# A change to a kernel

A Trainium2 kernel in raw Bass. Each change is traced through the code before it is run; then its result is given, and at the end why.

## The inputs

From the reference program:

~~~python
D_MODEL = 2048
BATCH = 1
SEQ = 256
DEPTH = 1
CONV_WIDTH = D_MODEL // 2
CONV_K = 3
HEAD_DIM = 128
ATTN_WIDTH = D_MODEL // 2
N_HEADS = ATTN_WIDTH // HEAD_DIM
D_FF = 4 * D_MODEL
BLOCK_Q = 128
EPS = 1e-6
SPLIT_SIZES = (CONV_WIDTH, CONV_WIDTH, CONV_WIDTH,
               ATTN_WIDTH, ATTN_WIDTH, ATTN_WIDTH,
               N_HEADS, D_MODEL, D_MODEL)
IN_COLS = sum(SPLIT_SIZES)
SPLIT_POINTS = tuple(int(v) for v in np.cumsum(SPLIT_SIZES)[:-1])
MIX_WIDTH = D_MODEL
ATTN_WIDTH_2 = MIX_WIDTH // 2
ATTN_HEADS = ATTN_WIDTH_2 // HEAD_DIM
POOL_WIDTH = MIX_WIDTH - ATTN_WIDTH_2
POOL_WINDOWS = (2, 4, 8, 16)
POOL_GROUPS = len(POOL_WINDOWS)
POOL_GROUP_WIDTH = POOL_WIDTH // POOL_GROUPS
IN_WIDTH = 3 * ATTN_WIDTH_2 + POOL_WIDTH
MOBA_BLOCK = 256
MOBA_TOPK = 3
Q_CHUNK = 64
REL_BUCKETS = 32
REL_MAX_DIST = 1024
D_FF_2 = 256 * ((8 * D_MODEL // 3 + 255) // 256)
CONV_WIDTH_2 = 3
NEG = -1e30
_drawn_inputs = setup_inputs
def setup_inputs(seed=0):
    out = dict(first_inputs(seed))
    for name, value in second_inputs(seed + 1).items():
        if name != "x":
            out[name + "_2"] = value
    return out
def setup_inputs(seed=0):
    import zlib
    import numpy as np
    out = dict(_drawn_inputs(seed))
    spreads = {}
    factors = {'b_gate': 8.0,
     'g_mlp': 3.001,
     'attn_norm_g_2': 4.535,
     'q_norm_g_2': 8.0,
     'k_norm_g_2': 8.0,
     'ffn_norm_g_2': 4.358,
     'conv_b_2': 8.0}
    for name, (base, spread) in spreads.items():
        noise = np.random.default_rng([zlib.crc32(name.encode()), seed]).standard_normal(out[name].shape)
        drawn = base * np.exp(spread * noise) if base else spread * noise
        out[name] = __import__('jax').numpy.asarray(drawn.astype(out[name].dtype))
    for name, factor in factors.items():
        out[name] = (out[name] * factor).astype(out[name].dtype)
    return out
~~~

## The kernel

This version passes the check below. Parts that the changes do not touch are left out, as marked.

~~~python
import concourse.bass as bass
from concourse import mybir
from contextlib import ExitStack
from dataclasses import dataclass, field
P = 128
T = 256
D = 2048
NKC = D // P
CW = 1024
FF2 = 5632
FT = FF2 // P
EPS = 1e-6
SCALE = 128.0 ** -0.5
NR = 5
NS = 5
# ... lines 16 to 18 left out
UNIT = 1024
SEVEN = {"ff": (2, 4), "down8": (4, 5), "down6": (3,)}
X_ENDS = (256, 512, 1024, 1536, 2048)
X_PIECE = (0, 1, 2, 2, 3, 3, 4, 4)
C_ID, C_J, C_TRI, C_ONE, C_M, C_IC = 0, 128, 256, 384, 512, 768
# ... lines 24 to 42 left out
    def wait_ge(self, sem, value):
        if self.seen.get(id(sem), 0) < value:
            self.seen[id(sem)] = value
            self.eng.wait_ge(sem, value)
    def made(self, signal=None, key=None):
        signal = signal or self.step
        signal.n += 1
        if key is not None:
            signal.value[key] = signal.n
        self.now = signal.sem, signal.n
        return signal.sem, 1
class Nothing:
    def then_inc(self, sem, value):
        return self
class Counting:
    def wait_ge(self, sem, value):
        return None
# ... lines 60 to 71 left out
class Item:
# ... lines 73 to 85 left out
    def end(self):
# ... lines 87 to 99 left out
class Plan:
    def __init__(self, io):
        self.io, self.units, self.ents, self.made, self.ent_of = io, [], [], {}, {}
# ... lines 103 to 105 left out
        key = (w.tensor.name, w.offset, row0, tuple(kcs), col0, ncols)
        if key not in self.made:
# ... lines 108 to 192 left out
    def second_half(self):
# ... lines 194 to 223 left out
        self.put("up gate", ("gate", 0), self.wide(up, 0, ALLK, 0), ("X", "ff2"), args={"g": 0},
                 mid={2: [("turn x", "ff2", 3)], 4: [("columns", "r4", "wo", 4)]})
        for si, (g0, g1) in enumerate(SEGS):
            for g in range(g0, g1):
                self.put("up val", ("val", g), self.wide(up, 0, ALLK, FF2 + 512 * g), ("X", "ff2"),
                         mid={1: [("spread", "r4")]} if g == 0 else {},
                         args={"g": g, "c0": 4 * (g - g0), "name": f"down{2 * (g1 - g0)}", "u": ("down", si)})
                if g + 1 < FT // 4:
                    self.put("up gate", ("gate", g + 1), self.wide(up, 0, ALLK, 512 * (g + 1)), ("X", "ff2"),
# ... lines 233 to 237 left out
def build(nc, io):
    f32, f32r = mybir.dt.float32, mybir.dt.float32r
    ALU, AF, AX = mybir.AluOpType, mybir.ActivationFunctionType, mybir.AxisListType.X
    add, sub, mul, mx = ALU.add, ALU.subtract, ALU.mult, ALU.max
    ctx = ExitStack()
    with ctx:
        def sb(name, shape, dt=f32, c=ctx):
# ... lines 245 to 261 stand in the diff
        NC = sb("NC", [P, 64])
        SQ = sb("SQ", [P, 512])
        ER = sb("ER", [8, 384])
        with ExitStack() as c:
            Q1 = sb("Q1", [P, 8, T], c=c)
# ... lines 267 to 270 left out
            LF2 = sb("LF2", [P, 2, 40], c=c)
            FTR = sb("FTR", [16, T], c=c)
        with ExitStack() as c:
            sb("QKpad", [P, 4096], c=c)
            OH = sb("OH", [32, 512], c=c)
            RELT = sb("RELT", [32, 8], c=c)
            VR = sb("VR", [P, 4, P], c=c)
        with ExitStack() as c:
            sb("SQpad", [P, 2048], c=c)
            SQA = sb("SQA", [P, 4, T], c=c)
            SQB = sb("SQB", [P, 4, T], c=c)
        MHL = sb("MHL", [P, NKC, 2 * T], f32r)
        with ExitStack() as c:
            AXH = sb("AXH", [P, 2, 4, P], f32r, c=c)
            AXL = sb("AXL", [P, 2, 4, P], f32r, c=c)
            AS = sb("AS", [P, 4, P], c=c)
            EV = sb("EV", [P, 2, 512], c=c)
            sb("QK2pad", [P, 4096 - 1536 - 2048], c=c)
            GF = sb("GF", [P, D], c=c)
        with ExitStack() as c:
            Q2 = sb("Q2", [P, 8, T], c=c)
            K2 = sb("K2", [P, 8, T], c=c)
            V2 = sb("V2", [P, 2, 1024], c=c)
# ... lines 294 to 299 stand in the diff
        TQ = TB[:].rearrange("p a b -> p (a b)")[:, 0:1024].rearrange("p (a b) -> p a b", a=4)
        ERD = nc.dram_tensor("er_scratch", [P, 8, 384], f32).ap()
        ID = CONST[:, C_ID:C_ID + P]
        DG = SQ[:, 0:2 * P].rearrange("p (b n) -> p b n", b=2)
        ZERO = SQ[:, 2 * P:3 * P]
        ONE = CONST[:, C_ONE:C_ONE + P]
# ... lines 306 to 309 left out
        SUMS = {"first": NC[:, 0:8], "mix": NC[:, 0:8], "wo": NC[:, 0:8], "end": NC[:, 0:8], "end gain": NC[:, 8:16]}
        MS, MS2, TMP = NC[:, 16:18], NC[:, 18:20], NC[:, 20:22]
        R = {n: NC[:, 24 + 2 * i:26 + 2 * i] for i, n in enumerate(("r1", "r2", "rf", "r3", "r4"))}
        GAIN = {"mix": G_MIX, "mlp": G_MLP, "at2": G_AT2, "ff2": G_FF2}
        BUF = {"X": XHL, "M": MHL, "A": AHL, "C": CHL}
        QKV = {("q", 0): (Q1, 0), ("q", 1): (Q1, 4), ("k", 0): (K1, 0), ("k", 1): (K1, 4)}
        ATT = {1: (V1, AHL), 2: (V2, MHL)}
        s_raw = [sem(f"s_raw{i}") for i in range(NR)]
# ... lines 318 to 320 left out
        s_out = [sem("s_out0"), sem("s_out1")]
        all_signals = []
        def signals(names):
            made = [Signal(sem("s_" + n)) for n in names.split()]
            all_signals.extend(made)
            return made
        used, used_half, gm_up, vec_up, rel_up, turned, spread_up, logf_up, run_up, scores, probs_up, mix_up, norm_up = (
            signals("used used_half gm_up vec_up rel_up turned spread_up logf_up run_up scores probs_up mix_up norm_up"))
        hi, x_hi, part_hi, sum_hi, copied, squared, root, gate, tap, exps, probs, placed, softplus, cr_hi, pair1, rooted, act_step = (
            signals("hi x_hi part_hi sum_hi copied squared root gate tap exps probs placed softplus cr_hi pair1 rooted act_step"))
        lo, t_made, x_lo, summed, summing, left, evacuated, scaled, multiplied, tapped, mean, column, diagonal, row = (
            signals("lo t_made x_lo summed summing left evacuated scaled multiplied tapped mean column diagonal row"))
        zero_made, gm_in, lf_zero, logit, run_in, row_in, shifted, normed, norm_left, mixed, masked, most, stored, pool_in, dve_step = (
            signals("zero_made gm_in lf_zero logit run_in row_in shifted normed norm_left mixed masked most stored pool_in dve_step"))
        plan = Plan(io)
        plan.first_half()
        plan.second_half()
        units, ents, items = plan.units, plan.ents, plan.items
        def landed(u):
            return s_raw[u % NR], 16 * (u // NR + 1)
        def raw_view(u):
            _, per, n = units[u]
            return RAW[:, u % NR, 0:per * n].rearrange("p (k n) -> p k n", k=per)
        def wview(buf, e):
            what, u = ents[e]
            _, per, n = units[u] if what != "b22" else (None, 1, 512)
            return buf[:, e % NS, 0:per * n].rearrange("p (k n) -> p k n", k=per)
        def paired(e):
            return WH[:, e % NS, 0:NKC * 16].rearrange("p (k n) -> p k n", k=NKC)
        def pieces(e):
            what, u = ents[e]
            n = units[u][1] * units[u][2]
            raw, high, low = RAW[:, u % NR, 0:n], WH[:, e % NS, 0:n], WL[:, e % NS, 0:n]
# ... lines 354 to 404 left out
        item_of = {it.key: it for it in items}
# ... lines 406 to 410 left out
        def sync(e):
            own = Own(e, None)
            waiting = list(small)
            for i, (src, _, _) in enumerate(units):
                if i < NR:
                    c0 = X_ENDS[i - 1] if i else 0
                    e.dma_start(XT[:, :, c0:X_ENDS[i]], xd[:, :, c0:X_ENDS[i]]).then_inc(s_x[i], 16)
# ... lines 418 to 420 left out
                e.dma_start(raw_view(i), src).then_inc(s_raw[i % NR], 16)
                if i % ER_STEP == 0 and 2 <= i // ER_STEP < 18:
                    r = slice(8 * (i // ER_STEP - 2), 8 * (i // ER_STEP - 1))
                    own.wait_ge(*row_in["er"])
# ... lines 425 to 430 left out
                if i == BIAS_AFTER:
                    own.wait_ge(s_er, er_all)
                    own.wait_ge(*used[branches_end])
# ... lines 434 to 437 left out
            for g in range(2):
                for half in range(2):
                    own.wait_ge(*stored[g, half, 1])
# ... lines 441 to 444 left out
        def tensor(e):
            own = Own(e, None)
            mm, transpose = e.matmul, e.transpose
# ... lines 448 to 452 left out
            def zeros(n):
                for i in range(n):
                    mm(PS[:, 6, 0:P], ZERO, ZERO, start=True, stop=True)
            def first(s, u):
                bank = 4 + u % 4
                own.wait_ge(s_x[X_PIECE[u]], 16)
                if u == 3:
                    own.wait_ge(*gm_in["gm"])
                if u >= 4:
# ... lines 462 to 469 stand in the diff
            def vec(s):
                b = take(s)
                own.wait_ge(s_const, 16)
                own.wait_ge(s_vr, all_rows)
                for g, n in enumerate((122, 120, 128, 128)):
                    t = transpose(PS[:, b, g * P:g * P + n], VR[0:n, g, :], ID[0:n, 0:n])
                t.then_inc(*own.made(vec_up, "vec"))
                free[s] = row_in, "vec"
            def rel(s):
                b = take(s)
                own.wait_ge(s_rel, rel_all)
                mm(PS[0:8, b, 0:384], RELT[:], OH[:, 0:384], start=True, stop=True).then_inc(*own.made(rel_up, "rel"))
                free[s] = row_in, "er"
            def spread(s, key):
                b = take(s)
                own.wait_ge(*diagonal[key])
                for tb in range(2):
                    t = mm(PS[:, b, tb * P:(tb + 1) * P], ONE, DG[:, tb, :], start=True, stop=True)
                t.then_inc(*own.made(spread_up, key))
                free[s] = row, key
            def log_f(s):
                b = take(s)
                own.wait_ge(*evacuated["f"])
                own.wait_ge(*lf_zero["lf"])
# ... lines 494 to 497 left out
            def running(s):
                b = take(s)
                own.wait_ge(*logit["lf"])
# ... lines 501 to 504 left out
                mm(PS[0:40, b + 1, P:T], LF2[:, 1, :], TRI, start=False, stop=True).then_inc(*own.made(run_up, "run"))
                free[s] = row_in, "cr"
            def score(s, block, h):
                b = take(s)
                if block == 1:
                    own.wait_ge(*evacuated["q", h])
                    own.wait_ge(*evacuated["k", h])
                    own.wait_ge(*row_in["cr"])
                    for i in range(4):
                        mm(PS[:, b + i, 0:384], SEL[:, 4 * h + i, :], CR[:], start=True, stop=False)
                else:
                    own.wait_ge(*normed["Q", h])
                    own.wait_ge(*normed["K", h])
                q, k = (Q1, K1) if block == 1 else (Q2, K2)
                for i in range(4):
                    H = 4 * h + i
# ... lines 521 to 524 left out
            def turn(s, block, h):
                b = take(s)
                own.wait_ge(*normed["P", block, h])
                for i in range(4):
                    for dst, src in ((0, 256), (128, 0), (256, 128)):
                        t = transpose(PS[:, b + i, dst:dst + P], PB[:, i, src:src + P], ID)
                t.then_inc(*own.made(probs_up, (block, h)))
                free[s] = probs, (block, h)
            def mix(s, block, h):
                vv, _ = ATT[block]
                b = take(s)
                own.wait_ge(*probs[block, h])
                own.wait_ge(*placed["v" if block == 1 else "V", h])
                for i in range(4):
                    c = (4 * h + i) * P
                    mm(PS[:, b + i, 0:T], vv[:, 0, c:c + P], PT[:, i, 0:T], start=True, stop=False)
                    t = mm(PS[:, b + i, P:T], vv[:, 1, c:c + P], PT[:, i, T:384], start=False, stop=True)
                t.then_inc(*own.made(mix_up, (block, h)))
                free[s] = mixed, (block, h)
            def turn_x(s, of, g):
                b = take(s)
                s_piece, key = piece(of, g)
                own.wait_ge(*s_piece[key])
# ... lines 548 to 554 stand in the diff
                sq = SQA if key[0] == "Q" else SQB
                b = take(s)
                own.wait_ge(*squared[key])
                for h in range(4):
                    t = mm(PS[:, b + h // 2, (h % 2) * T:(h % 2 + 1) * T], ONE, sq[:, h, :], start=True, stop=True)
                t.then_inc(*own.made(norm_up, key))
                free[s] = norm_left, key
            def pooled(s, it):
                features(it)
            small_products = {"first": first, "vec": vec, "rel": rel, "spread": spread, "log f": log_f, "running": running,
                              "scores": score, "turn": turn, "mix": mix, "turn x": turn_x, "head norm": head_norm,
                              "pooled": pooled}
            def between(it, n):
# ... lines 568 to 570 left out
            def features(it):
                b, x = take(it.side), BUF[it.src[0]]
                for n, p in enumerate(it.parts):
                    own.wait_ge(*lo[p.ent])
                    h, l = wview(WH, p.ent), wview(WL, p.ent)
# ... lines 576 to 585 left out
                    t.then_inc(*own.made(used, p.ent))
                    between(it, n)
                free[it.side] = left, it.key
            def gates(it):
                b, (p,) = take(it.side), it.parts
                own.wait_ge(*lo[p.ent])
                for kc in p.kcs:
                    t = mm(PS[0:16, b, :], paired(p.ent)[:, kc, :], XHL[:, kc, :], start=kc == 0, stop=kc == NKC - 1)
                t.then_inc(*own.made(used, p.ent))
                free[it.side] = evacuated, "f"
            def tokens(it):
                b, x = take(it.side), BUF[it.src[0]]
                for i, p in enumerate(it.parts):
                    own.wait_ge(*lo[p.ent])
# ... lines 600 to 607 left out
                    t.then_inc(*own.made(used, p.ent))
# ... lines 609 to 614 left out
            def group(it):
                b, x = take(it.side), MHL
                sevens = [n for n, st in enumerate(it.steps) if st.seven]
                for n, st in enumerate(it.steps):
# ... lines 619 to 621 left out
                    if not st.seven:
                        end = n == len(it.steps) - 1
                        for half, ent in enumerate(st.ents):
                            own.wait_ge(*lo[ent])
# ... lines 626 to 637 left out
                            t.then_inc(*own.made(used, ent))
# ... lines 639 to 642 left out
                    own.wait_ge(*summed[it.args["u"], i])
# ... lines 644 to 646 left out
                    for ent, work in zip(st.ents, (((bp, a11, 0, o, c), (b, a12, 1, False, False)),
# ... lines 648 to 650 left out
                        own.wait_ge(*lo[ent])
# ... lines 652 to 654 left out
                        t.then_inc(*own.made(used, ent))
# ... lines 656 to 659 left out
            own.wait_ge(*zero_made["zero"])
# ... lines 661 to 663 left out
            transpose(PS[:, 7, 0:16], VR[0:16, 0, :], ID[0:16, 0:16]).then_inc(*own.made(gm_up, "gm"))
# ... lines 665 to 698 left out
        def scalar(e):
# ... lines 700 to 705 left out
            def chain():
                if own.now:
                    own.wait_ge(*own.now)
            def split_to(last):
                while at["split"] <= min(last, len(ents) - 1):
# ... lines 711 to 713 left out
                    if what in ("t13", "t24"):
                        own.wait_ge(*t_made[u])
                    else:
                        own.wait_ge(*landed(u + (what == "b22")))
                    if i >= NS:
                        own.wait_ge(*used[i - NS])
                    act(high, raw, AF.Copy).then_inc(*own.made(hi, i))
# ... lines 721 to 759 left out
            def fold(it):
# ... lines 761 to 765 left out
                e.copy(TA[:], wide_ps(it, T, 2 * T)).then_inc(*own.made(copied, it.key))
# ... lines 767 to 772 left out
            def split_product(dst, c0, key, made_by):
                chain()
                own.wait_ge(*made_by[key])
                act(dst[:, c0:c0 + 4, 0:T], TA[:], AF.Copy).then_inc(*own.made(part_hi, key))
# ... lines 777 to 782 left out
            def log_f():
                chain()
                own.wait_ge(*logit["ab"])
# ... lines 786 to 789 left out
                act(AB, AB, AF.Ln, bias=ONE[:, 0:1]).then_inc(*own.made(softplus, "lf"))
                e.preload_act_table_set(LN_EXP)
                yield from nothing(2)
            def running():
                own.wait_ge(*run_up["run"])
                b = 4 * (item_of["cc", 0].side ^ 1)
                for c, n in ((0, T), (T, P)):
                    act(CR[:, c:c + n], PS[0:40, b + 1, 0:n], AF.Copy, scale=-1.0).then_inc(
                        *(own.made(cr_hi, "cr") if c else own.made()))
                yield
            def value(it):
                half = it.args["half"]
                dst, rc = (V1, "r1") if it.key[0] == "v" else (V2, "r3")
                own.wait_ge(*used[it.end])
                own.wait_ge(*column[rc])
                for tb in range(2):
                    act(dst[:, tb, 512 * half:512 * half + 512], PS[:, 4 * it.side + tb, :], AF.Copy,
                        scale=R[rc][:, tb:tb + 1]).then_inc(*(own.made(placed, it.key) if tb else own.made()))
                yield
            def softmax(block, h):
                yield from nothing(2)
                own.wait_ge(*most[block, h])
# ... lines 812 to 818 left out
            def turn(s, block, h):
# ... lines 820 to 823 left out
                e.copy(PT[:], PS[:, 4 * s:4 * s + 4, 0:384]).then_inc(*own.made(probs, (block, h)))
                yield
            def mix(s, block, h):
# ... lines 827 to 829 left out
                act(dst[:, 4 * h:4 * h + 4, 0:T], PS[:, 4 * s:4 * s + 4, 0:T], AF.Copy).then_inc(
                    *own.made(part_hi, ("mix", block, h)))
                yield
            def taps(dst, key, t0, up):
                own.wait_ge(*multiplied[key])
                for i in range(4):
# ... lines 836 to 841 left out
                    t.then_inc(*(own.made(tap, key) if i == 3 else own.made()))
# ... lines 843 to 857 left out
            def gates(it):
# ... lines 859 to 861 left out
                own.wait_ge(*scaled[it.key])
# ... lines 863 to 883 left out
            def residual(it):
                yield
                own.wait_ge(*evacuated[it.key])
                squares(it.args["sums"], it.args["g"], 512)
                yield
            def sums_x(it):
                u = it.args["u"]
                for i, pair in enumerate(SEVEN[it.args["name"]]):
                    if pair // 2 == it.args["c0"] // 4:
                        chain()
                        own.wait_ge(*summing[u, i])
                        if i in sum_used:
                            own.wait_ge(*used[sum_used[i]])
                        act(AXH[:, i], AS[:], AF.Copy).then_inc(*own.made(sum_hi, (u, i)))
# ... lines 898 to 908 left out
            def sevens(it, ent):
                own.wait_ge(*used[ent])
                if free["EV"]:
                    own.wait_ge(*left[free["EV"]])
                chain()
                e.copy(EV[:, 0, :], PS[:, 4 * (it.side ^ 1), :]).then_inc(*own.made(pair1, it.key))
                free["EV"] = it.key
                yield from nothing(4)
            def final_rest(key, gs):
                for g in gs:
                    own.wait_ge(*evacuated[key if len(gs) == 1 else ("final", g)])
                    squares("end", g, 512)
                    yield
                    yield
                    own.wait_ge(*multiplied["gain", g])
                    squares("end gain", g, 512)
# ... lines 925 to 928 left out
            def final(it):
                yield
                yield from final_rest(it.key, (it.args["g"],))
            def qk(it):
                yield from fold(it)
                free["TA"] = evacuated, it.key
                yield
                sq, c0 = SQA if it.key[0] == "Q" else SQB, it.args["c0"]
                chain()
                own.wait_ge(*evacuated[it.key])
                if c0:
                    own.wait_ge(*norm_up[it.key[0], 0])
                act(sq[:], (Q2 if it.key[0] == "Q" else K2)[:, c0:c0 + 4, :], AF.Square).then_inc(
                    *own.made(squared, it.key))
                yield
            def head_norm(s, key):
                ps = PS[:, 4 * s:4 * s + 2, :]
                r, tmp = (x.rearrange("p (a h) t -> p a (h t)", a=2) for x in (TA[:], TQ))
                chain()
                own.wait_ge(*norm_up[key])
                own.wait_ge(*shifted["eps"])
# ... lines 950 to 956 left out
                act(tmp, r, AF.Square).then_inc(*own.made(rooted, key))
                free["TA"] = normed, key
                yield from nothing(4)
            def pool(it):
                yield from fold(it)
                chain()
                own.wait_ge(*multiplied[it.key])
                e.copy(TA[:], TC[:, :, 16:272]).then_inc(*own.made(tap, it.key))
# ... lines 965 to 968 left out
            def pooled(it):
                yield from fold(it)
                i = it.args["i"]
                own.wait_ge(*left[it.key])
                for j in range(4):
                    c = P_SC + 4 * i + j
                    act(MHL[:, 8 + 4 * i + j, 0:T], TA[:, j, :], AF.Copy, scale=VEC[:, c:c + 1]).then_inc(
# ... lines 976 to 978 left out
            def up_gate(it):
# ... lines 980 to 983 left out
                own.wait_ge(*tapped[it.key])
                act(TA[:], TB[:, :, 0:T], AF.Sigmoid).then_inc(*own.made(gate, it.key))
# ... lines 986 to 996 left out
            def out(it):
                g = it.args["g"]
                for half in range(2):
                    own.wait_ge(*stored[g, half, 0])
# ... lines 1001 to 1006 left out
            def parts(it):
                for n, p in enumerate(it.parts):
# ... lines 1009 to 1012 left out
                    for what, *args in it.mid.get(n, ()):
# ... lines 1014 to 1020 left out
                        elif what == "columns 2":
                            work.later(columns2())
                        elif what == "log f":
                            work.later(log_f())
                        elif what == "running":
                            work.later(running())
                        elif what == "scores":
                            work.later(softmax(*args))
                        elif what == "turn":
                            work.later(turn(s, *args))
                        elif what == "mix":
                            work.later(mix(s, *args))
                        elif what == "turn x":
                            work.later(turn_x(s, *args))
                        elif what == "head norm":
                            work.later(head_norm(s, *args))
                        elif what == "pooled":
                            parts(args[0])
                            work.flush()
                            g = pooled(args[0])
                            next(g)
                            work.later(g)
            free["EV"] = None
            e.dma_start(CONST[:, 0:P], io["const"][:, 0:P]).then_inc(s_id, 16)
            e.dma_start(VR[0:16, 0, :], rows(io["g_mix"])).then_inc(s_gm, 16)
            e.preload_act_table_set(LN_EXP)
            split_to(0)
            first(0)
            first(1)
            for it in items:
                if it.kind == "f":
                    split_to(it.end)
                    split_to(it.end + AHEAD)
                elif it.steps:
                    sevens_of = [st for st in it.steps if st.seven]
                    for st in it.steps:
# ... lines 1057 to 1062 left out
                        if st.seven:
                            sum_used[sevens_of.index(st)] = st.ents[-1]
# ... lines 1065 to 1079 left out
        def vector(e):
# ... lines 1081 to 1084 left out
            def chain():
                own.wait_ge(*own.now)
            def sums13(u):
# ... lines 1088 to 1091 left out
                if b > a:
                    tt(T13.rearrange("p (h n) -> p h n", h=2), RAW[:, b, :].rearrange("p (h n) -> p h n", h=2),
                       RAW[:, a:a + 2, 0:512], sub).then_inc(*own.made())
                else:
                    tt(T13[:, 0:512], RAW[:, b, 0:512], RAW[:, a, 0:512], sub).then_inc(*own.made())
                    chain()
                    tt(T13[:, 512:1024], RAW[:, b, 512:1024], RAW[:, b, 0:512], sub).then_inc(*own.made())
            def sums24(u):
                a, b = u % NR, (u + 1) % NR
                chain()
                tt(T24[:, 0:512], RAW[:, b, 512:1024], T13[:, 0:512], sub).then_inc(*own.made())
                chain()
                tt(T24[:, 512:1024], RAW[:, a, 512:1024], T24[:, 0:512], sub).then_inc(*own.made(t_made, u))
            def split_to(last):
                while at["split"] <= min(last, len(ents) - 1):
# ... lines 1107 to 1109 left out
                    own.wait_ge(*hi[i])
                    tt(low, raw, high.bitcast(f32), sub).then_inc(*own.made(lo, i))
# ... lines 1112 to 1116 left out
            def split_bank(of, c, ps):
                own.wait_ge(*x_hi[of, c])
                for i in range(2):
                    g = GAIN[of] + c + i
                    stt(XHL[:, c + i, T:2 * T], ps[:, T * i:T * i + T], VEC[:, g:g + 1], XHL[:, c + i, 0:T].bitcast(f32),
                        mul, sub).then_inc(*own.made(x_lo, (of, c + i)))
# ... lines 1123 to 1126 left out
            def vec(s):
                b = 4 * s
                for c0, c1 in ((16, 122), (128, 248), (256, 512)):
                    chain()
                    own.wait_ge(*vec_up["vec"])
                    e.tensor_copy(VEC[:, c0:c1], PS[:, b, c0:c1]).then_inc(*own.made(row_in, "vec"))
            def rel(s):
                chain()
                own.wait_ge(*rel_up["rel"])
                e.tensor_copy(ER[:], PS[0:8, 4 * s, 0:384]).then_inc(*own.made(row_in, "er"))
            def mean_square(dst, of, k, eps, key):
                chain()
                own.wait_ge(*squared[of, k - 1])
                e.tensor_reduce(dst, SUMS[of].rearrange("p (b g) -> p b g", b=2)[:, :, 0:k], AX, add).then_inc(*own.made())
                chain()
                ts(dst, dst, 1.0 / D, eps, mul, add).then_inc(*own.made(mean, key))
            def newton(dst, ms, key):
                chain()
                own.wait_ge(*root[key])
# ... lines 1146 to 1153 left out
                tt(dst, dst, TMP, mul).then_inc(*own.made(column, key))
            def diagonals(key):
# ... lines 1156 to 1158 left out
                for tb in range(2):
                    chain()
                    ts(DG[:, tb, :], ID, R[key][:, tb:tb + 1], None, mul).then_inc(*own.made(diagonal, key))
# ... lines 1162 to 1166 left out
            def columns2():
# ... lines 1168 to 1174 left out
                ts(MS2, MS2, EPS, None, add).then_inc(*own.made(mean, "r3"))
# ... lines 1176 to 1178 left out
                tt(R["r3"], R["r3"], R["rf"], mul).then_inc(*own.made(column, "r3"))
                diagonals("r3")
                yield
            def fold(it):
                chain()
                own.wait_ge(*copied[it.key])
                tt(TA[:], TA[:], wide_ps(it, 0, T), add).then_inc(*own.made(left, it.key))
                yield
                if it.key in FRESH:
# ... lines 1188 to 1191 left out
                    e.tensor_copy(RB[:], PS[:, 4 * SPREAD_SIDE[row_key], 0:T]).then_inc(*own.made(row, row_key))
# ... lines 1193 to 1196 left out
            def split_product(dst, c0, key):
                chain()
                own.wait_ge(*part_hi[key])
                tt(dst[:, c0:c0 + 4, T:2 * T], TA[:], dst[:, c0:c0 + 4, 0:T].bitcast(f32), sub).then_inc(
                    *own.made(evacuated, key))
            def proj(it):
                yield from fold(it)
                dst, c0 = QKV[it.key]
                chain()
                stt(dst[:, c0:c0 + 4, :], TA[:], SCALE if it.key[0] == "q" else 1.0, over4(RB[:]), mul, mul).then_inc(
# ... lines 1207 to 1256 left out
            def softmax(s, block, h):
# ... lines 1258 to 1261 left out
                if block == 1:
                    for i in range(4):
                        H = 4 * h + i
# ... lines 1265 to 1293 left out
            def mix(s, block, h):
# ... lines 1295 to 1297 left out
                tt(dst[:, 4 * h:4 * h + 4, T:2 * T], PS[:, 4 * s:4 * s + 4, 0:T], dst[:, 4 * h:4 * h + 4, 0:T].bitcast(f32),
                   sub).then_inc(*own.made(mixed, (block, h)))
                yield
            def taps(dst, key, cols, signal):
                yield
                own.wait_ge(*tap[key])
# ... lines 1304 to 1315 left out
            def cc(it):
                yield from fold(it)
                chain()
                tt(TB[:, :, 0:T], TA[:], over4(RB[:]), mul).then_inc(*own.made(evacuated, it.key))
                yield
            def cv(it):
# ... lines 1322 to 1325 left out
                tt(TC[:, :, 2:258], TA[:], TB[:, :, 0:T], mul).then_inc(*own.made(multiplied, it.key))
                yield
                yield from taps(TB[:, :, 0:T], it.key, lambda j, i: CONV1 + 8 * j + 4 * it.args["half"] + i, evacuated)
            def cb(it):
# ... lines 1330 to 1333 left out
                tt(TA[:], TA[:], TB[:, :, 0:T], mul).then_inc(*own.made(multiplied, it.key))
# ... lines 1335 to 1341 left out
            def conv(it):
                yield from fold(it)
                chain()
                own.wait_ge(*gate["gc", it.args["g"]])
                tt(TB[:, :, 0:T], TB[:, :, 0:T], TA[:], mul).then_inc(*own.made(evacuated, it.key))
                yield
            def attn(it):
# ... lines 1349 to 1351 left out
                own.wait_ge(*gate["ga", g])
# ... lines 1353 to 1355 left out
                tt(TA[:], TA[:], TB[:, :, 0:T], add).then_inc(*own.made(multiplied, it.key))
# ... lines 1357 to 1362 left out
            def residual(it):
                g, b, r = it.args["g"], 4 * it.side, it.args["scaled"]
                own.wait_ge(*used[it.end])
                if r:
                    for tb in range(2):
                        x = XT[:, tb, 512 * g:512 * g + 512]
                        chain()
                        stt(x, x, R[r][:, tb:tb + 1], PS[:, b + tb, :], mul, add).then_inc(*own.made(evacuated, it.key))
                else:
                    x4 = XT[:, :, 512 * g:512 * g + 512]
                    chain()
                    tt(x4, x4, PS[:, b:b + 2, :], add).then_inc(*own.made(evacuated, it.key))
                yield
                yield
            def sums_x(it):
                u, c0 = it.args["u"], it.args["c0"]
                for i, pair in enumerate(SEVEN[it.args["name"]]):
                    if pair // 2 == c0 // 4:
# ... lines 1381 to 1385 left out
                        tt(AS[:, 1, :], AS[:, 0, :], a11, sub).then_inc(*own.made())
                        chain()
                        tt(AS[:, 2, :], a11, a21, sub).then_inc(*own.made())
                        chain()
                        tt(AS[:, 3, :], a12, AS[:, 1, :], sub).then_inc(*own.made(summing, (u, i)))
                        chain()
                        own.wait_ge(*sum_hi[u, i])
                        tt(AXL[:, i], AS[:], AXH[:, i].bitcast(f32), sub).then_inc(*own.made(summed, (u, i)))
                        yield
            def ff(it):
# ... lines 1396 to 1399 left out
                stt(TA[:], TA[:], 0.0, TA[:], mx, mul).then_inc(*own.made(multiplied, it.key))
# ... lines 1401 to 1404 left out
            def half_sums(it, half, key):
# ... lines 1406 to 1409 left out
                own.wait_ge(*used[it.steps[-1].ents[half]])
                tt(x4, x4, PS[:, b:b + 2, :], add).then_inc(*own.made(evacuated, key))
# ... lines 1412 to 1415 left out
            def sevens(it):
# ... lines 1417 to 1422 left out
                own.wait_ge(*pair1[it.key])
# ... lines 1424 to 1436 left out
                tt(xr, xr, PS[:, b + 3, None, :].to_broadcast([P, 2, 512]), add).then_inc(*own.made(left, it.key))
                yield
            def final_rest(gs):
                for g in gs:
# ... lines 1441 to 1443 left out
                    own.wait_ge(*squared["end", g])
                    own.wait_ge(s_gf, 16)
                    tt(x4, x4, GF[:, None, 512 * g:512 * g + 512].to_broadcast([P, 2, 512]), mul).then_inc(
                        *own.made(multiplied, ("gain", g)))
# ... lines 1448 to 1454 left out
            def final(it):
                g, b = it.args["g"], 4 * it.side
                x4 = XT[:, :, 512 * g:512 * g + 512]
                chain()
                own.wait_ge(*used[it.end])
                tt(x4, x4, PS[:, b:b + 2, :], add).then_inc(*own.made(evacuated, it.key))
                yield
                yield from final_rest((g,))
            def qk(it):
                yield from fold(it)
                dst, c0 = (Q2 if it.key[0] == "Q" else K2), it.args["c0"]
                chain()
                stt(dst[:, c0:c0 + 4, :], TA[:], 1.0, over4(RB[:]), mul, mul).then_inc(*own.made(evacuated, it.key))
                yield
                yield
            def head_norm(s, key):
                ps = PS[:, 4 * s:4 * s + 2, :]
                tmp = TQ.rearrange("p (a h) t -> p a (h t)", a=2)
                dst, gcol = (Q2, Q_G) if key[0] == "Q" else (K2, K_G)
                d4 = dst[:, 4 * key[1]:4 * key[1] + 4, :]
                yield
                chain()
                own.wait_ge(*rooted[key])
                stt(tmp, ps, P * EPS, tmp, add, mul).then_inc(*own.made(norm_left, key))
# ... lines 1479 to 1485 left out
                stt(d4, d4, VEC[:, gcol:gcol + 1], TA[:], mul, mul).then_inc(*own.made(normed, key))
                yield
            def pool(it):
# ... lines 1489 to 1491 left out
                tt(TC[:, :, 16:272], TA[:], over4(RB[:]), mul).then_inc(*own.made(multiplied, it.key))
# ... lines 1493 to 1498 left out
                own.wait_ge(*tap[it.key])
# ... lines 1500 to 1512 left out
                for j, buf, w in sums:
# ... lines 1514 to 1519 left out
                    stt(o[:, :, 16:T], buf[:, j:j + 2, 32:272], 1.0 / w, o[:, :, 16:T], mul, sub).then_inc(*own.made())
                    chain()
                    tt(o[:, :, 0:16], buf[:, j:j + 2, 16:32], o[:, :, 0:16], sub).then_inc(*own.made(shifted, it.key))
# ... lines 1523 to 1525 left out
            def pooled(it):
                yield from fold(it)
                i = it.args["i"]
                for j in range(4):
                    c, n = P_SC + 4 * i + j, 8 + 4 * i + j
                    own.wait_ge(*part_hi["pooled", 4 * i + j])
                    stt(MHL[:, n, T:2 * T], TA[:, j, :], VEC[:, c:c + 1], MHL[:, n, 0:T].bitcast(f32), mul, sub).then_inc(
                        *own.made(pool_in, 4 * i + j))
                yield
            def up_gate(it):
# ... lines 1536 to 1541 left out
                tt(TC[:, :, 2:258], TA[:], over4(RB[:]), mul).then_inc(*own.made(multiplied, it.key))
# ... lines 1543 to 1545 left out
                own.wait_ge(*gate[it.key])
                tt(TB[:, :, 0:T], TB[:, :, 0:T], TA[:], mul).then_inc(*own.made(evacuated, it.key))
                yield
            def up_val(it):
# ... lines 1550 to 1552 left out
                tt(TC[:, :, 2:258], TA[:], over4(RB[:]), mul).then_inc(*own.made(multiplied, it.key))
# ... lines 1554 to 1556 left out
                tt(TA[:], TA[:], TB[:, :, 0:T], mul).then_inc(*own.made(shifted, it.key))
# ... lines 1558 to 1561 left out
            def out(it):
                g = it.args["g"]
                for half in range(2):
                    for tb in range(2):
# ... lines 1566 to 1570 left out
                        else:
                            own.wait_ge(*used[it.steps[-1].ents[half]])
                        tt(o, o, PS[:, 4 * it.side + 2 * half + tb, :], add).then_inc(*own.made(stored, (g, half, tb)))
# ... lines 1574 to 1616 left out
            e.memset(ZERO, 0.0).then_inc(*own.made(zero_made, "zero"))
            own.wait_ge(*gm_up["gm"])
            e.tensor_copy(VEC[:, 0:16], PS[:, 7, 0:16]).then_inc(*own.made(gm_in, "gm"))
# ... lines 1620 to 1622 left out
            for it in items:
                if it.key == "f":
                    for_gates()
                elif it.key == ("cc", 0):
                    chain()
                    e.memset(TC[:, :, 0:2], 0.0).then_inc(*own.made())
                elif it.key == ("ff", 3, 1):
                    chain()
                    own.wait_ge(s_wp, 16)
                    tt(BIAS[:], BIAS[:], over4(M, 8), add).then_inc(*own.made())
                elif it.key == ("Q", 0):
                    chain()
                    e.memset(SM[:, 2:3], EPS).then_inc(*own.made(shifted, "eps"))
                if it.kind == "f":
                    split_to(it.end)
                    split_to(it.end + AHEAD)
                elif it.steps:
                    sevens_of = [st for st in it.steps if st.seven]
                    for st in it.steps:
                        for ent in st.ents:
                            split_to(ent)
# ... lines 1644 to 1714 left out
~~~

## The check

Each version is built for the chip and then run in the instruction-level simulator with its race detector on. The run must end, and the outputs must be finite and agree with the reference within bounds. A version can fail by a data race, a semaphore race, a deadlock, NaN or inf, wrong values, a read of memory that it has not written, or a refusal by the build. The simulator fills memory that was never written with NaN and refuses most reads of bytes that still belong to an earlier tile.

## Change 1, to the kernel above

~~~diff
--- before.py
+++ after.py
@@ -245,17 +245,18 @@
             return c.enter_context(nc.sbuf_tensor(name, shape, dt))
         def sem(name):
             return ctx.enter_context(nc.semaphore(name))
-        RAW = sb("RAW", [P, NR, UNIT])
-        WH = sb("WH", [P, NS, UNIT], f32r)
-        WL = sb("WL", [P, NS, UNIT], f32r)
+        XHL = sb("XHL", [P, NKC, 2 * T], f32r)
+        with ExitStack() as c:
+            XTR = sb("XTR", [P, 2, D], f32r, c=c)
         XT = sb("XT", [P, 2, D])
-        XHL = sb("XHL", [P, NKC, 2 * T], f32r)
         TA = sb("TA", [P, 4, T])
         TB = sb("TB", [P, 4, 272])
         TC = sb("TC", [P, 4, 272])
         PB = sb("PB", [P, 4, 384])
         PT = sb("PT", [P, 4, 384])
         VEC = sb("VEC", [P, 512])
+        with ExitStack() as c:
+            IDR = sb("IDR", [P, P], f32r, c=c)
         CONST = sb("CONST", [P, C_N])
         RB = sb("RB", [P, T])
         SM = sb("SM", [P, 128])
@@ -294,6 +295,9 @@
             BIAS = sb("BIAS", [P, 8, T], c=c)
         AHL = sb("AHL", [P, 8, 2 * T], f32r)
         CHL = sb("CHL", [P, 8, 2 * T], f32r)
+        RAW = sb("RAW", [P, NR, UNIT])
+        WH = sb("WH", [P, NS, UNIT], f32r)
+        WL = sb("WL", [P, NS, UNIT], f32r)
         PS = ctx.enter_context(nc.psum_tensor("PS", [P, 8, 512], f32))
         T13 = PB[:].rearrange("p a b -> p (a b)")[:, 0:1024]
         T24 = PT[:].rearrange("p a b -> p (a b)")[:, 0:1024]
@@ -462,8 +466,8 @@
                     own.wait_ge(*x_lo["mix", 2 * (u - 4) + 1])
                 for c in range(2):
                     for tb in range(2):
-                        t = transpose(PS[:, bank, c * T + tb * P:c * T + (tb + 1) * P],
-                                      XT[:, tb, (2 * u + c) * P:(2 * u + c + 1) * P], ID)
+                        t = transpose(PS[:, bank, c * T + tb * P:c * T + (tb + 1) * P].bitcast(f32r),
+                                      XTR[:, tb, (2 * u + c) * P:(2 * u + c + 1) * P], IDR[:])
                 t.then_inc(*own.made(turned, ("mix", u)))
                 if u == 7:
                     free[1] = x_lo, ("mix", 15)
@@ -548,7 +552,8 @@
                 for i in range(4):
                     for tb in range(2):
                         o = (i % 2) * T + tb * P
-                        t = transpose(PS[:, b + i // 2, o:o + P], XT[:, tb, 512 * g + P * i:512 * g + P * i + P], ID)
+                        t = transpose(PS[:, b + i // 2, o:o + P].bitcast(f32r),
+                                      XTR[:, tb, 512 * g + P * i:512 * g + P * i + P], IDR[:])
                 t.then_inc(*own.made(turned, (of, g)))
                 free[s] = x_lo, (of, 4 * g + 3)
             def head_norm(s, key):
~~~

### Trace

1. The diff in order.
 - Allocation: `RAW`, `WH`, `WL` leave the front. `XHL` goes first. `XTR` [128, 2, 2048] f32r opens in its own `ExitStack`, which closes before `XT` is allocated.
 - `IDR` [128, 128] f32r gets the same treatment before `CONST`.
 - `RAW`, `WH`, `WL` return after `CHL`.
 - `first`: the transposes read `XTR` and `IDR[:]`, and write banks 4 to 7 of `PS` through an f32r bitcast.
 - `turn_x`: the same substitution on banks `b` and `b + 1`. No semaphore line changes.

2. Where do `XTR` and `XT` lie? `XTR` takes 2 x 2048 x 4 = 16384 bytes per partition, then its scope closes. The next allocation is `XT`, with the same byte count, so a released region is reoccupied from its start. The kernel already depends on such reuse: `QKpad` is 16384 bytes, the size of two [8, 256] f32 buffers, so that `OH` starts beyond them. `XTR[:, tb, c]` and `XT[:, tb, c]` then name the same byte, `tb * 8192 + 4 * c`.

3. `IDR` takes 512 bytes, then `CONST` starts there. `C_ID` is 0, so `ID` is columns 0 to 127, bytes 0 to 511: exactly `IDR`. The row pitches of the two tensors differ in name only, since partition and byte offset are what address SBUF. The identity arrives by `e.dma_start(CONST[:, 0:P], ...)` on `s_id`.

4. Does the move of `RAW`, `WH`, `WL` put them under something live? The scope before `AHL` holds `Q2`, `K2`, `V2`, `BIAS`: 4 x 8192 = 32768 bytes. `AHL` plus `CHL` are 2 x 8 x 512 x 4 = 32768, so the end coincides. The `AXH` scope is 4096 + 4096 + 2048 + 4096 + 2048 + 8192 = 24576, shorter. The scopes beneath `MHL` (32768 bytes) have unprinted lines; they would need to exceed 65536 bytes to reach `RAW`. Their printed members are far smaller, though the unseen sizes are not established. The permanent buffers are permuted, and both new names add no lasting bytes.

5. Who writes the bytes of `XTR` before the first read? Nobody under that name. For u = 0, `first` waits on `s_x[X_PIECE[0]]` = `s_x[0]` at 16; sync loads columns 0 to 255 into `XT` with that increment, and u = 0 reads columns 0 to 255. For u = 3, `X_PIECE` is 2, loaded columns 512 to 1023, read 768 to 1023. For u = 7, piece 4 loads 1536 to 2047, read 1792 to 2047. A memory that keeps bytes by address holds the data.

6. Later reads: `turn_x` waits `own.wait_ge(*s_piece[key])` from `piece(of, g)`, then reads columns 512g to 512g + 511. Residual writes go to `XT[:, :, 512 * g:512 * g + 512]`, the same bytes. `piece` itself is left out, but its wait still precedes the same addresses. The opposite direction, a residual overwriting while a transpose reads, keeps the same `turned` increment on the last transpose. The Trainium skill's TensorE page states that MATMULs start and complete in program order, so the last one covers its predecessors.

7. Is the operand legal? Input, identity and output are all f32r, 4 bytes; the PSUM page of the Trainium skill states that a transpose writes the input dtype uncast. Each output is 128 columns, 512 bytes. In `first`, c = 1, tb = 1 ends at 256 + 128 + 128 = 512 columns: one bank. In `turn_x`, i = 3 reaches bank `b + 1`, column 512.

8. Are values lost? `XT` holds full f32, not values rounded into f32r as `act(high, raw, AF.Copy)` makes. An arithmetic product with f32r could drop low bits, and `stt(XHL[:, c + i, T:2 * T], ...)` takes the low part from the same bank, so it would not restore them. A transpose moves data uncast by that same PSUM rule, so full words reach the bank. A builder test on f32r producers, or on `XTR` having none under its name, is not visible here and remains the residual risk.

9. Forecast: addresses, waits and dtypes agree in every traced trip. The riskiest access is `XTR` in `turn_x`, reading unrounded f32 written as `XT`; the equal 16384-byte reuse and the kept `own.wait_ge(*s_piece[key])` close its address and order. No certain fault was found, so a pass is expected, with a build refusal or lost precision as the remaining chances.

Verdict before the run: it passes the check (chance of passing: 71 in 100).

### Result

The version read memory that it had not written, or went out of bounds.

~~~text
RuntimeError: Attempt to read data for sbuf tensor IDR (id: 15) accessed memory that's potentially conflicting with
  - CONST (line 245, 
~~~

## Why change 1 failed

Another version passed the same check. Against the failing version (the hunks that bear on the fault; 6 others are left out):

~~~diff
--- before.py
+++ after.py
@@ -246,8 +246,6 @@
         def sem(name):
             return ctx.enter_context(nc.semaphore(name))
         XHL = sb("XHL", [P, NKC, 2 * T], f32r)
-        with ExitStack() as c:
-            XTR = sb("XTR", [P, 2, D], f32r, c=c)
         XT = sb("XT", [P, 2, D])
         TA = sb("TA", [P, 4, T])
         TB = sb("TB", [P, 4, 272])
@@ -255,8 +253,6 @@
         PB = sb("PB", [P, 4, 384])
         PT = sb("PT", [P, 4, 384])
         VEC = sb("VEC", [P, 512])
-        with ExitStack() as c:
-            IDR = sb("IDR", [P, P], f32r, c=c)
         CONST = sb("CONST", [P, C_N])
         RB = sb("RB", [P, T])
         SM = sb("SM", [P, 128])
@@ -466,8 +464,8 @@
                     own.wait_ge(*x_lo["mix", 2 * (u - 4) + 1])
                 for c in range(2):
                     for tb in range(2):
-                        t = transpose(PS[:, bank, c * T + tb * P:c * T + (tb + 1) * P].bitcast(f32r),
-                                      XTR[:, tb, (2 * u + c) * P:(2 * u + c + 1) * P], IDR[:])
+                        t = transpose(PS[:, bank, c * T + tb * P:c * T + (tb + 1) * P],
+                                      XT[:, tb, (2 * u + c) * P:(2 * u + c + 1) * P], ID)
                 t.then_inc(*own.made(turned, ("mix", u)))
                 if u == 7:
                     free[1] = x_lo, ("mix", 15)
@@ -552,16 +550,17 @@
                 for i in range(4):
                     for tb in range(2):
                         o = (i % 2) * T + tb * P
-                        t = transpose(PS[:, b + i // 2, o:o + P].bitcast(f32r),
-                                      XTR[:, tb, 512 * g + P * i:512 * g + P * i + P], IDR[:])
+                        t = transpose(PS[:, b + i // 2, o:o + P], XT[:, tb, 512 * g + P * i:512 * g + P * i + P], ID)
                 t.then_inc(*own.made(turned, (of, g)))
                 free[s] = x_lo, (of, 4 * g + 3)
             def head_norm(s, key):
-                sq = SQA if key[0] == "Q" else SQB
+                n = "QK".index(key[0])
                 b = take(s)
-                own.wait_ge(*squared[key])
-                for h in range(4):
-                    t = mm(PS[:, b + h // 2, (h % 2) * T:(h % 2 + 1) * T], ONE, sq[:, h, :], start=True, stop=True)
+                own.wait_ge(*ones_in["one"])
+                own.wait_ge(*square_lo[key])
+                for a in range(2):
+                    mm(PS[:, b + a, :], ONER[:], SQH[n][:, 2 * a:2 * a + 2, :], start=True, stop=False)
+                    t = mm(PS[:, b + a, :], ONER[:], SQL[n][:, 2 * a:2 * a + 2, :], start=False, stop=True)
                 t.then_inc(*own.made(norm_up, key))
                 free[s] = norm_left, key
             def pooled(s, it):
~~~

The message reports a read of `IDR` whose bytes are "potentially conflicting with" `CONST`.

`IDR` is opened in its own `ExitStack`, which closes before `CONST = sb("CONST", [P, C_N])`, so `CONST` takes the released place. No printed line writes `IDR`. The identity arrives through `e.dma_start(CONST[:, 0:P], io["const"][:, 0:P])`, so the simulator counts those bytes as `CONST`'s. The transposes in `first` and `turn_x` then read `IDR[:]`, and the stated check refuses a read of bytes that still belong to an earlier tile; here the message names `CONST` as the tensor in conflict. The reader is likely the first transpose of `first`; the printed text is cut before naming it.

`XTR` lies over `XT` in the same way. The message does not name it, and no run shows it alone.

The deciding rule comes from the check's statement and the message: for most reads, bytes must be written under the name that reads them. In the repair, removing both scopes and reading `XT` and `ID` again cures this, because no second name remains.

For the reported fault only the checker objects. By allocation order the bytes are the same, and the waits on `s_x` and `piece` are unchanged. Whether an f32r transpose keeps full fp32 words on the chip is a separate matter: the Trainium skill's PSUM page says transposes write the input dtype uncast, but gives no measurement of an f32r transpose. Not run.

The trace in hindsight. Step 5 asked the right question, answered "Nobody under that name", and then dropped it with "A memory that keeps bytes by address holds the data". Step 3 had made the same assumption for `IDR`: "partition and byte offset are what address SBUF". The check's own sentence about bytes that belong to an earlier tile contradicts the assumption for `IDR`, and the printed load of these bytes names `CONST`. Step 6 repeated the assumption when it counted residual writes to `XT` as writes of the bytes that `XTR` reads.

Step 2 took the kernel's existing overlays as precedent. Printed overlays such as `AXH`, `AXL` and `Q2` are written under their own names (`act(AXH[:, i], AS[:], ...)`), which is what protects them. `IDR` and `XTR` have no such write.

Step 9 treated the equal addresses as closing the riskiest access, and stated that no certain fault was found. It also picked the wrong access: it named `XTR` in `turn_x`, while the run refused a read of `IDR`. The byte sums in step 4 and the bank ends in step 7 recount correctly. Step 8 noticed that `XTR` might have no producer under its name, but left that as a possible test of the builder and did not ask the same of `IDR`, where the simulator's stated refusal applied. Its build refusal did not occur; its precision doubt was not reached.

To carry over. When a change opens a second tensor name over released SBUF bytes to view another tensor as f32r, look for a write under that new name before its first read. Equal addresses do not satisfy this simulator's ownership check.
